# A change to a kernel

A Trainium2 kernel in Tile. Each change is traced through the code before it is run; then its result is given, and at the end why.

## The inputs

From the reference program:

~~~python
D_MODEL = 1024
BATCH = 1
SEQ = 256
DEPTH = 2
N_A_LAYERS = DEPTH // 2
N_B_LAYERS = DEPTH - N_A_LAYERS
SSM_EXPAND = 2
D_INNER = SSM_EXPAND * D_MODEL
SSM_HEAD_DIM = 64
SSM_HEADS = D_INNER // SSM_HEAD_DIM
SSM_GROUPS = 4
SSM_HEADS_PER_GROUP = SSM_HEADS // SSM_GROUPS
SSM_STATE = 128
SSM_CONV = 4
SSM_CHUNK = 128
SSM_CONV_DIM = D_INNER + 2 * SSM_GROUPS * SSM_STATE
SSM_IN_DIM = D_INNER + SSM_CONV_DIM + SSM_HEADS
ATT_HEAD_DIM = 64
ATT_HEADS = D_MODEL // (2 * ATT_HEAD_DIM)
ATT_V_DIM = 2 * ATT_HEAD_DIM
ATT_BLOCK = 128
K_DIM = ATT_HEADS * 2 * ATT_HEAD_DIM
V_TOTAL = ATT_HEADS * ATT_V_DIM
NUM_BUCKETS = 32
MAX_DISTANCE = 128
FFN_DIM = 256 * ((8 * D_MODEL // 3 + 255) // 256)
FFN_CONV = 3
EPS = 1e-6
DEPTH_2 = 1
N_HEADS = 8
HEAD_DIM = 64
N_KV_HEADS = 2
IDX_HEADS = 8
IDX_DIM = 64
TOPK_MAX = 256
Q_BLOCK = 64
N_BUCKETS = 32
D_RNN = D_MODEL
N_RNN_BLOCKS = 8
RNN_BLOCK = D_RNN // N_RNN_BLOCKS
RNN_CONV = 4
LRU_C = 8.0
D_FF = 2816
N_IN = 5448
def setup_inputs(seed=0):
    out = dict(first_inputs(seed))
    for name, value in second_inputs(seed + 1).items():
        if name != "x":
            out[name + "_2"] = value
    return out
def setup_inputs(seed=0):
    import zlib
    import numpy as np
    out = dict(_drawn_inputs(seed))
    spreads = {}
    factors = {'ssm_d': 3.976,
     'kv_ln_g': 3.937,
     'k_norm_g': 5.424,
     'attn_ln_g': 5.41,
     'q_norm_g': 5.448,
     'subln_g': 5.476,
     'ffn_ln_g': 2.894,
     'ffn_conv_b': 2.849,
     'g_mix_2': 4.929,
     'b_in_2': 6.929,
     'conv_rnn_b_2': 8.0,
     'b_rg_2': 61.268,
     'b_ig_2': 48.455,
     'g_ffn_2': 6.378,
     'conv_ffn_b_2': 33.894,
     'g_final_2': 7.986,
     'rel_bias_2': 3.173}
    for name, (base, spread) in spreads.items():
        noise = np.random.default_rng([zlib.crc32(name.encode()), seed]).standard_normal(out[name].shape)
        drawn = base * np.exp(spread * noise) if base else spread * noise
        out[name] = jnp.asarray(drawn.astype(out[name].dtype))
    for name, factor in factors.items():
        out[name] = (out[name] * factor).astype(out[name].dtype)
    return out
~~~

## The kernel

This version passes the check below. Parts that the changes do not touch are left out, as marked.

~~~python
import math
from collections import deque
from contextlib import ExitStack
import numpy as np
import concourse.bass as bass
import concourse.tile as tile
from concourse import mybir
F32 = mybir.dt.float32
F32R = mybir.dt.float32r
AF = mybir.ActivationFunctionType
ALU = mybir.AluOpType
AX = mybir.AxisListType
PSUM = bass.MemoryType.PSUM
DRAM = bass.MemoryType.DRAM
D, T, KT = 1024, 256, 8
# ... lines 16 to 18 left out
LAM_INIT = 0.8 - 0.6 * math.exp(-0.3)
NEG = -1e30
PHASES = ("mamba", "ffn0", "attn", "ffn1", "dsa", "ffn2")
CHUNK = 2048
SOLO = 3
PAR_AT = 6
NRAW = 4
# ... lines 26 to 32 stand in the diff
ADA_UNITS = {"ffn0": (20, 44, 0), "ffn0_out": (1, 16, 14), "attn": (5, 22, 16), "attn_out": (0, 1, 0), "ffn1": (20, 44, 8),
             "ffn1_out": (1, 16, 14), "dsa": (4, 58, 28), "dsa_out": (0, 1, 0), "ffn2": (12, 40, 16),
             "ffn2_out": (0, 1, 0)}
ADA_ORDER = list(range(8, 16)) + list(range(8)) + list(range(16, 48))
ATTN_ORDER = [("k", 0), ("q", 0), ("k", 1), ("q", 1), ("v", 0), ("v", 1), ("k", 2), ("q", 2),
# ... lines 38 to 40 left out
def _plan(phases):
    P = []
    def b8(src, c0, w=128):
        P.append((src, _rows(0, 8), [(c0, c0 + w)]))
    def down(src, nk):
        for m in range(8):
            k = 0
            while k < nk:
                n = min(8, nk - k)
                P.append((src, _rows(k, n), [(128 * m, 128 * m + 128)]))
                k += n
    def ffn(up, dn):
        for j in range(NF):
            b8(up, 128 * j)
            b8(up, FF + 128 * j)
        down(dn, NF)
    def forma(src, c0, n):
        for c in range(n):
            for h in range(2):
                P.append((src, _rows(4 * h, 4), [(c0 + 256 * c, c0 + 256 * c + 256)]))
    for ph in phases:
        if ph == "mamba":
            b8("ssm_in_w", 5120, 32)
            for t in range(8):
                b8("ssm_in_w", 4096 + 128 * t)
            for t in range(16):
                b8("ssm_in_w", 2048 + 128 * t)
            for t in range(16):
                b8("ssm_in_w", 128 * t)
            for m in range(AHEAD):
                P.append(("ssm_out_w", _rows(0, 8), [(128 * m, 128 * m + 128)]))
            for m in range(8):
                for k in range(0 if m >= AHEAD else 8, 16, 8):
                    P.append(("ssm_out_w", _rows(k, 8), [(128 * m, 128 * m + 128)]))
        elif ph == "ffn0":
            ffn("ffn_up_w0", "ffn_down_w0")
        elif ph == "ffn1":
            ffn("ffn_up_w1", "ffn_down_w1")
        elif ph == "attn":
# ... lines 80 to 82 left out
        elif ph == "dsa":
            w = "w_in_2"
            for t in range(4):
                P.append((w, _rows(0, 8), [(64 * t, 64 * t + 64), (64 * t + 256, 64 * t + 320)]))
# ... lines 87 to 94 left out
            for m in range(8):
                P.append(("w_o_attn_2", [[(64 * t, 64 * t + 64), (64 * t + 256, 64 * t + 320)] for t in range(4)],
                          [(128 * m, 128 * m + 128)]))
                P.append(("w_o_rnn_2", _rows(0, 8), [(128 * m, 128 * m + 128)]))
            down("w_out_2", 8)
        elif ph == "ffn2":
            ffn("w_up_2", "w_down_2")
    pieces = []
    for src, rows, cols in P:
        nk, nc_ = len(rows), sum(b - a for a, b in cols)
        pieces.append((src, rows, cols, nk, nc_))
    chunks = []
    for i, p in enumerate(pieces):
        n = p[3] * p[4]
        if len(chunks) < SOLO or chunks[-1]["n"] + n > CHUNK:
            off = chunks[-1]["off"] + chunks[-1]["n"] if chunks else 0
            chunks.append({"off": off, "n": 0, "p": []})
        chunks[-1]["p"].append((i, chunks[-1]["n"]))
        chunks[-1]["n"] += n
    return pieces, chunks
_PC = {}
_PN = [0]
def _param_layout():
# ... lines 118 to 131 left out
    add("g_ffn_2", 8); add("conv_ffn_w_2", 132); add("conv_ffn_b_2", 44); add("g_final_2", 8)
# ... lines 133 to 151 left out
class Net:
    NS = 5
    RB = 4
    def __init__(self, ctx, tc, a, phases, dbg=None):
# ... lines 156 to 163 left out
        P = lambda n, b, **k: ctx.enter_context(tc.tile_pool(name=n, bufs=b, **k))
        self.cp = P("const", 1)
        self.rawp = P("raw", self.RB)
        self.whp = P("wh", self.NS)
        self.wlp = P("wl", self.NS)
        self.xp = P("xn", 1)
        self.tp = P("tmp", 2)
        self.mm = P("mm", 3, space=PSUM)
        self.axp = P("ax", 5, space=PSUM)
        self.dr = P("dr", 1, space=DRAM)
        self.par = self.cp.tile([128, NPAR], F32, name="par")
        self.con = self.cp.tile([128, NCON], F32, name="con")
        self.x = self.cp.tile([128, 8, T], F32, name="x")
        self.half = self.cp.tile([128, 8], F32, name="half")
# ... lines 178 to 191 stand in the diff
        self.ns, self.nu = 0, 0
        self.bg = deque()
# ... lines 194 to 206 stand in the diff
        t = self.rawp.tile([128, CHUNK], F32, name="raw")
        self.nc.sync.dma_start(t[:, :c["n"]], bass.AP(tensor=w.tensor, offset=w.offset + 128 * c["off"],
                                                      ap=[[c["n"], 128], [1, c["n"]]]))
        self.raw[j] = t
# ... lines 211 to 214 left out
    def split(self, pool=False):
        i = self.ns
        if i >= len(self.pieces):
            return
        self.ns += 1
        nc = self.nc
        j, off = self.where[i]
        n = self.pieces[i][3] * self.pieces[i][4]
# ... lines 223 to 233 stand in the diff
        if i == self.chunks[j]["p"][-1][0]:
            del self.raw[j]
            if j + self.RB < len(self.chunks):
                self.load_chunk(j + self.RB)
    def piece(self, src):
        i = self.nu
        while self.ns <= i:
            self.split()
        self.nu += 1
        assert self.pieces[i][0] == src, (self.pieces[i], src)
        return self.spl.pop(i)
    def table(self, name):
        if name == self.tname:
            return
        self.tname = name
        p = self.nc.scalar.preload_act_table_set(name)
        for i in self.tuse:
            self.after(p, i)
        self.tload, self.tuse = p, [p]
    def after(self, later, earlier):
        self.tc.add_manual_dep(later.ins, earlier.ins.name,
                               mybir.DependencyInfo(mybir.DependencyClass.NoSync, mybir.DependencyReason.DATA),
                               reason="order of the tables")
    def act(self, out, in_, func, **k):
        i = self.nc.scalar.activation(out, in_, func, **k)
        self.after(i, self.tload)
        self.tuse.append(i)
# ... lines 261 to 265 left out
    def later(self, n, fn):
        self.q.append([n, fn])
    def step(self, bg=1):
        self.q, q = [], self.q
        for n, fn in q:
            if n <= 1:
                fn()
            else:
                self.q.append([n - 1, fn])
        for fn in self.sched.pop(self.now, ()):
            fn()
        self.now += 1
        self.since += 1
        lead = LEADS.get(self.part_of, ())
        lead = min(lead[self.since - 1] if self.since <= len(lead) else self.NS, self.cap)
        for _ in range(2):
            if self.ns < self.nu + lead:
                self.split(self.since in POOLED.get(self.part_of, ()))
        self.gate = None
        if self.adaq and self.rate is not None:
            a, b, n = ADA_UNITS[self.rate]
            if a <= self.now - self.rate_at < b:
                self.ada(n / (b - a))
        for _ in range(bg):
            if self.bg:
                self.bg.popleft()()
    def at(self, n, fn):
        assert n >= self.now
        self.sched.setdefault(n, []).append(fn)
    def rest(self):
        for n in sorted(self.sched):
            for fn in self.sched.pop(n):
                fn()
    def flush(self):
        while self.q:
            self.q, q = [], self.q
            for n, fn in q:
                if n <= 1:
                    fn()
                else:
                    self.q.append([n - 1, fn])
    def drain(self):
        while self.bg:
            self.bg.popleft()()
    def pipe(self, n, stages, first=None):
        order = list(range(len(stages)))[::-1]
        if first is not None:
            order.remove(first)
            order.insert(0, first)
        for t in range(n + len(stages) - 1):
# ... lines 316 to 319 left out
            self.bg.append(unit)
    def ps(self):
        return self.mm.tile([128, 512], F32, name="mm")
    def ax(self):
        return self.axp.tile([128, 512], F32, name="ax")
    def P(self, n, i=0, w=1):
        o, _ = _PC[n]
        return self.par[:, o + i:o + i + w]
    def mmB(self, out, src, kx, xh, xl, first, last, m=128):
        wh, wl = self.piece(src)
        n = len(kx)
        for a, k in enumerate(kx):
            h, l = wh[:, a * m:a * m + m], wl[:, a * m:a * m + m]
# ... lines 333 to 339 stand in the diff
        nc = self.nc
        nc.vector.memset(rw[:, :, :, T:T + 2].bitcast(F32), 0.0)
        nc.scalar.activation(rw[:, 0, :, T], sh, AF.Copy)
        nc.vector.tensor_tensor(rw[:, 1, :, T], sh, rw[:, 0, :, T].bitcast(F32), op=ALU.subtract)
# ... lines 344 to 362 stand in the diff
            if shift:
                c = self.tp.tile([128, 1], F32, name="rc", bufs=3)[0:m, :]
# ... lines 365 to 371 stand in the diff
        k = 0
        while k < nk:
            n = min(8, nk - k)
            self.mmB(pt, src, range(k, k + n), xh, xl, k == 0, k + n == nk, m)
            k += n
            if k >= nk:
                self.later(delay, lambda: post(pt))
            self.step(bg)
    def square(self, k, last=False):
# ... lines 381 to 394 stand in the diff
        for i, p in enumerate(parts):
            for tt in range(2):
                mm = nc.tensor.matmul(st[:, tt:tt + 1], p[:, tt * 128:tt * 128 + 128], self.ones,
                                 start=(i == 0 and tt == 0), stop=i == len(parts) - 1, skip_group_check=True)
                if behind is not None:
                    self.after(mm, behind)
        rs = self.tp.tile([128, 2], F32, name="rs")
# ... lines 402 to 413 stand in the diff
        self.nc.vector.tensor_tensor(l, y, h.bitcast(F32), op=ALU.subtract)
    def xn(self, i=0):
        h = self.xp.tile([128, 8, T], F32R, name=f"xh{i}")
        l = self.xp.tile([128, 8, T], F32R, name=f"xl{i}")
        return h, l
# ... lines 419 to 426 stand in the diff
                if self.part_of in DEFER:
                    self.at(self.now + k // DEFER[self.part_of], lambda k=k: part(k))
                else:
                    part(k)
        def part(k):
            y = self.tp.tile([128, T], F32, name="ny")
            nc.vector.scalar_tensor_tensor(y, self.x[:, k, :], g(k), self.rsb, op0=ALU.mult, op1=ALU.mult)
            if shift is None:
                self.split_act(y, h[:, k, :], l[:, k, :])
            else:
# ... lines 437 to 445 stand in the diff
        nc = self.nc
        if scale is None:
            nc.vector.tensor_tensor(self.x[:, m, :], pt, self.x[:, m, :], op=ALU.add)
        else:
# ... lines 450 to 455 stand in the diff
        if m == 7:
            self.cap = END_LEAD
    def start_dsa(self):
        nc, P = self.nc, self.P
# ... lines 460 to 462 left out
        self.act(la[:, 0], la[:, 0], AF.Exp, scale=-1.0)
# ... lines 464 to 470 left out
    def ada_in(self, stage):
        self.rate, self.rate_at = stage, self.now
    def ada_start(self, pool):
# ... lines 474 to 477 left out
        self.sc = pool.tile([128, D], F32, name="silu_c", bufs=1)
        c = self.a["c"]
        nc.sync.dma_start(self.sc, bass.AP(tensor=c.tensor, offset=c.offset, ap=[[0, 128], [1, D]]))
# ... lines 481 to 484 left out
    def ada_load(self):
        m, h = self.adal[self.adan]
        self.adan += 1
        t = self.adap.tile([128, D // 2], F32, name="ada")
        w = self.a["wada"]
        self.nc.sync.dma_start(t, bass.AP(tensor=w.tensor, offset=w.offset + (2 * m + h) * 65536,
                                          ap=[[D // 2, 128], [1, D // 2]]))
        self.adat.append(t)
    def ada(self, n):
        nc = self.nc
        self.due += n
        while self.adaq and self.due >= 1:
# ... lines 497 to 503 left out
            self.after(i, self.pace)
# ... lines 505 to 515 left out
    def mamba(self, pool, nxt):
        nc = self.nc
        P, ident = self.P, self.ident
        U = self.con[:, C_U:C_U + 128]
        SL = self.con[:, C_SL:C_SL + 128]
        rw = self.rw
        self.since, self.part_of = 0, "mamba"
        xh, xl = self.norm(lambda k: P("ssm_ln_g", k))
# ... lines 524 to 530 left out
        def post_dt(pt):
            s = tl("dtT", [32, T])
            nc.scalar.activation(s, pt, AF.Copy)
            p = self.ax()
            for c in range(2):
                nc.tensor.transpose(p[:, c * 32:c * 32 + 32], s[:, c * 128:c * 128 + 128], ident[0:32, 0:32])
            u = tl("dtu", [128, 2, 32])
            nc.vector.tensor_tensor(u, p[:, 0:64].rearrange("p (c h) -> p c h", c=2),
                                    P("dt_bias", 0, 32)[:, None, :].to_broadcast([128, 2, 32]), op=ALU.add)
# ... lines 540 to 542 left out
            self.act(e, e, AF.Exp, scale=-1.0)
# ... lines 544 to 552 left out
            nc.vector.scalar_tensor_tensor(av, dt, -1.0, ea[:, None, :].to_broadcast([128, 2, 32]),
                                           op0=ALU.mult, op1=ALU.mult)
            p = self.ax()
            nc.tensor.matmul(p[:, 0:64], U, av.rearrange("p c h -> p (c h)"), start=True, stop=True)
            nc.tensor.matmul(p[:, 64:96], SL, av[:, 0, :], start=True, stop=True)
            p2 = self.ax()
            for c in range(2):
                nc.tensor.matmul(p2[0:32, c * 128:c * 128 + 128], av[:, c, :], U, start=True, stop=True)
            nc.vector.tensor_copy(acs.rearrange("p c h -> p (c h)"), p[:, 0:96])
            nc.vector.tensor_scalar(nacs.rearrange("p c h -> p (c h)"), p[:, 0:64], -1.0, None, op0=ALU.mult)
            at = tl("acsT", [32, T])
            nc.vector.tensor_copy(at, p2[0:32, 0:T])
# ... lines 565 to 573 stand in the diff
                w = lambda k: P("ssm_conv_w", k * 24 + ct)
                nc.scalar.activation(cv, pt, AF.Identity, scale=w(3), bias=P("ssm_conv_b", ct))
                for d in range(1, 4):
                    nc.vector.scalar_tensor_tensor(cv[:, d:], pt[:, :T - d], w(3 - d), cv[:, d:],
                                                   op0=ALU.mult, op1=ALU.add)
                def act():
                    self.act(dest, cv, AF.Silu)
                    if cb is not None:
                        self.later(1, cb)
                self.later(1, act)
            return post
        def make_cb(g):
            p = self.ax()
# ... lines 587 to 589 left out
            pv = p[:, 0:384].rearrange("p (b l) -> p b l", b=3)
            nc.vector.tensor_tensor(CB[:, g, 0:2, :], pv[:, 0:3:2, :],
                                    U[:, None, :].to_broadcast([128, 2, 128]), op=ALU.mult)
            nc.scalar.activation(CB[:, g, 2, :], pv[:, 1, :], AF.Copy)
        for t in range(8):
# ... lines 595 to 601 stand in the diff
        for t in range(16):
            self.tileB("ssm_in_w", 8, xh, xl, conv_post(t, xs[:, t, :]))
        self.out("xs", xs)
        self.out("BC", BC)
# ... lines 606 to 621 left out
        def s1(t):
            a = ABC.pop(t)
# ... lines 624 to 631 left out
            p = self.ax()
            for c in range(2):
                nc.tensor.transpose(p[:, c * 128:c * 128 + 128], xs[:, t, c * 128:c * 128 + 128], ident)
            E[t] = (e, p)
        def s2(t):
            e, p = E.pop(t)
            xd = tl("xd", [128, 2, 2, 64], 3)
            nc.vector.tensor_tensor(xd, p[:, 0:256].rearrange("p (c h d) -> p c h d", c=2, h=2),
                                    dt[:, :, 2 * t:2 * t + 2].rearrange("p c (h o) -> p c h o", o=1).to_broadcast([128, 2, 2, 64]),
# ... lines 641 to 643 left out
            nc.vector.tensor_tensor(mv, e.rearrange("p b h l -> p h b l"),
                                    CB[:, t // 4, None].to_broadcast([128, 2, 3, 128]), op=ALU.mult)
            M[t], XD[t] = m, xd
        def s3(t):
            m, xd = M.pop(t), XD.pop(t)
            p = self.ax()
# ... lines 650 to 654 left out
        def s4(t):
            p = YP.pop(t)
            nc.vector.scalar_tensor_tensor(xs[:, t, :], xs[:, t, :], P("ssm_d", t), p[:, 0:256],
                                           op0=ALU.mult, op1=ALU.add)
        def zpost(t):
            def post(pt):
                z[t] = tl("z", [128, T], 10)
                self.act(z[t], pt, AF.Tanh, scale=0.5)
                nc.vector.scalar_tensor_tensor(z[t], z[t], 1.0, pt, op0=ALU.add, op1=ALU.mult)
            return post
        RS = {}
        def s5(t):
            nc.gpsimd.tensor_tensor(xs[:, t, :], xs[:, t, :], z[t], op=ALU.mult)
            nc.scalar.activation(z[t], xs[:, t, :], AF.Square)
# ... lines 669 to 671 left out
        def s6(t):
            if t % 4 < 3:
                return
            self.rstd_bc([z[t - 3], z[t]], 2048, bcast=False)
            RS[t] = self.rs
        def s7(t):
            if t % 4 < 3:
                return
            bc = self.bcast(RS[t])
            for i in range(t - 3, t + 1):
                h, l = yt(i)
                nc.vector.scalar_tensor_tensor(xs[:, i, :], xs[:, i, :], hg[:, i:i + 1], bc, op0=ALU.mult, op1=ALU.mult)
                nc.scalar.activation(h, xs[:, i, :], AF.Copy)
                (nc.gpsimd if i % 4 < 2 else nc.vector).tensor_tensor(l, xs[:, i, :], h.bitcast(F32), op=ALU.subtract)
        self.table("exp_and_others")
# ... lines 687 to 691 left out
        with self.tc.manual_schedule(engines={mybir.EngineType.PE}):
            for t in range(16):
                self.tileB("ssm_in_w", 8, xh, xl, zpost(t))
            pts = []
            for m in range(AHEAD):
                pt = (self.ps() if m < HELD else self.ax())[:, 0:T]
                pts.append(self.tileB_f("ssm_out_w", 0, 8, 16, yH, yL, pt=pt))
            self.cap = self.NS - HELD
            ws = []
            for m in range(HELD):
                ws.append(self.piece("ssm_out_w"))
# ... lines 703 to 705 left out
            self.flush()
# ... lines 707 to 712 left out
            self.cap = self.NS
            for m in range(HELD):
                self.later(1, lambda m=m: self.add_x(m, pts[m]))
            self.step()
        for m in range(HELD, 8):
            self.out_tile(m)
            post = lambda pt, m=m: self.add_x(m, pt)
            if m < AHEAD:
                self.tileB_f("ssm_out_w", 8, 16, 16, yH, yL, post, pts[m])
            else:
                self.tileB_f("ssm_out_w", 0, 16, 16, yH, yL, post)
        self.flush()
# ... lines 725 to 730 left out
    def tileB_f(self, src, k, end, nk, fh, fl, post=None, pt=None, bg=1):
        nc = self.nc
        if pt is None:
            pt = self.ps()[0:128, 0:T]
        while k < end:
            n = min(8, nk - k)
            wh, wl = self.piece(src)
            for a in range(n):
                h, l = wh[:, a * 128:a * 128 + 128], wl[:, a * 128:a * 128 + 128]
# ... lines 740 to 743 left out
            if k >= nk:
                self.later(1, lambda: post(pt))
            self.step(bg)
        return pt
    def ffn(self, pool, up, down, gs, cw, cb, gate_first, nxt, shift=None, scale=None):
        nc, P = self.nc, self.P
        rw = self.rw
        up_name = {"ffn_up_w0": "ffn0", "ffn_up_w1": "ffn1", "w_up_2": "ffn2"}[up]
        self.table("silu_and_others")
        self.ada_in(up_name)
        self.since, self.part_of = 0, "ffn"
        xh, xl = self.norm(gs, shift=shift)
# ... lines 756 to 758 left out
        def conv(j, half):
            ct = j + NF * half
            def post(pt):
                w = lambda k: P(cw, k * 44 + ct)
                c = pool.tile([128, T], F32, name=f"cv{half}", bufs=3)
                nc.scalar.activation(c, pt, AF.Identity, scale=w(2), bias=P(cb, ct))
# ... lines 765 to 768 left out
                if half == 1:
                    self.later(1, lambda: comb(j))
            return post
        def comb(j):
            g, u = (cv.pop((j, 0)), cv.pop((j, 1))) if gate_first else (cv.pop((j, 1)), cv.pop((j, 0)))
            self.act(g, g, AF.Silu)
            nc.vector.tensor_tensor(u, g, u, op=ALU.mult)
            self.later(1, lambda: self.split_act(u, hh[:, j, :], hl[:, j, :]))
        for j in range(NF):
            for half in range(2):
                if 2 * j + half < NRAW:
                    self.tileR(up, rw, shift is not None, conv(j, half))
                else:
                    self.tileB(up, 8, xh, xl, conv(j, half))
        self.flush()
        self.ada_in(up_name + "_out")
        nxt()
        for m in range(8):
            self.out_tile(m)
            self.tileB(down, NF, hh, hl, lambda pt, m=m: self.add_x(m, pt, scale and scale(m)))
        self.flush()
    def bias_scr(self, name):
# ... lines 791 to 793 left out
        def rows():
            p = self.ax()
            nc.tensor.matmul(p[0:8, 0:256], self.P(name, 0, 8)[0:32, :], self.con[0:32, C_OH:C_OH + 256],
                             start=True, stop=True)
            r = self.tp.tile([8, 384], F32, name="rev")
            nc.gpsimd.memset(r[:, 256:384], NEG)
            nc.scalar.activation(r[:, 0:256], p[0:8, 0:256], AF.Copy, scale=8.0)
# ... lines 801 to 811 left out
    def scores(self, ps, qk):
        nc = self.nc
        for a, b, n in ((0, 128, 128), (128, 384, 256)):
            for p, (q_, k_) in zip(ps, qk):
                nc.tensor.matmul(p[:, a:b], q_[:, a:a + 128], k_[:, 0:n], start=True, stop=True)
    def attn(self, pool, nxt):
        nc, P, ident = self.nc, self.P, self.ident
        tl = lambda n, s, b=1, d=F32: pool.tile(s, d, name=n, bufs=b)
        self.table("exp_and_others")
        self.ada_in("attn")
        self.since, self.part_of = 0, "attn"
# ... lines 823 to 835 left out
        rkv, rq = self.rw, self.rq
# ... lines 837 to 840 left out
        def tok(w, c):
            xh, xl = xop[w]
            src = "q_w" if w == "q" else "kv_w"
            pt = self.ps()
            ws = [self.piece(src) for _ in range(2)]
            for tt in range(2):
                s = slice(tt * 128, tt * 128 + 128)
                o = pt[:, tt * 256:tt * 256 + 256]
                for k in range(8):
                    wh, wl = ws[k // 4]
                    cs = slice(k % 4 * 256, k % 4 * 256 + 256)
                    nc.tensor.matmul(o, xh[:, k, s], wh[:, cs], start=k == 0, stop=False)
                    nc.tensor.matmul(o, xh[:, k, s], wl[:, cs], start=False, stop=False)
                    mm = nc.tensor.matmul(o, xl[:, k, s], wh[:, cs], start=False, stop=k == 7)
                if not norm:
                    self.rstd_bc([self.acc, self.sq7], D, bcast=False, behind=mm)
                    norm.append(self.rs)
                if tt == 1:
                    self.later(1, lambda: (v_post if w == "v" else qk_post)(w, c, pt))
                self.step(1)
        def v_post(w, c, pt):
            for tt in range(2):
                nc.scalar.activation(v[:, tt, c * 256:c * 256 + 256], pt[:, tt * 256:tt * 256 + 256], AF.Copy,
                                     scale=norm[0][:, tt:tt + 1])
        def qk_post(w, c, pt):
            u = tl("u" + w, [128, 2, 4, 64], 2)
            for tt in range(2):
                nc.scalar.activation(u[:, tt].rearrange("p h d -> p (h d)"), pt[:, tt * 256:tt * 256 + 256], AF.Copy,
                                     scale=norm[0][:, tt:tt + 1])
            sq = tl("usq", [128, 2, 4, 64], 1)
            nc.scalar.activation(sq.rearrange("p a h d -> p (a h d)"), u.rearrange("p a h d -> p (a h d)"), AF.Square)
            ss = tl("uss", [128, 8], 2)
            nc.vector.tensor_reduce(ss, sq.rearrange("p a h d -> p (a h) d"), axis=AX.X, op=ALU.add)
            self.rsqrt(ss, ss, 64)
            self.later(QK_LAG, lambda: qk_post2(w, c, u, ss))
        def qk_post2(w, c, u, ss):
            uf = u.rearrange("p a h d -> p (a h) d")
            nc.gpsimd.tensor_tensor(uf, uf, ss.rearrange("p (h o) -> p h o", o=1).to_broadcast([128, 8, 64]), op=ALU.mult)
# ... lines 879 to 940 left out
        def a5(h):
            p, ss = OS.pop(h)
            o = tl("o", [128, 2, 128], 2)
            nc.vector.tensor_tensor(o, p[:, 0:256].rearrange("p (a d) -> p a d", a=2),
                                    ss.rearrange("p (a o) -> p a o", o=1).to_broadcast([128, 2, 128]), op=ALU.mult)
            for qt in range(2):
                nc.tensor.transpose(p[:, 256 + qt * 128:qt * 128 + 384], o[:, qt, :], ident)
            y = self.tp.tile([128, T], F32, name="ny")
            nc.scalar.activation(y, p[:, 256:512], AF.Copy, scale=sg)
            self.split_act(y, oh[:, h, :], ol[:, h, :])
        t0 = self.now
        post = {wc: t0 + 2 * i + 2 for i, wc in enumerate(ATTN_ORDER)}
        runs, last = {}, 0
        for h in range(8):
            c = h // 2
            t = max(last + 1, max(post["k", c], post["q", c]) + QK_LAG)
            last = t
            for f in (a0, a1, a2, a3):
                runs.setdefault(t, []).append((f, h))
                t += 1
            t = max(t, post["v", c] + 1 + h % 2)
            runs.setdefault(t, []).append((a4, h))
            runs.setdefault(t + O_LAG, []).append((a5, h))
# ... lines 964 to 969 left out
        self.flush()
# ... lines 971 to 976 left out
        self.flush()
    def dsa(self, pool, nxt):
        nc, P, ident = self.nc, self.P, self.ident
# ... lines 980 to 984 left out
        rw = self.rw
        self.since, self.part_of = 0, "dsa"
        self.ada_in("dsa")
        xh, xl = self.norm(lambda k: gm[:, k:k + 1], shift=lambda k: self.mod[:, k:k + 1])
# ... lines 989 to 997 left out
        def biased(dest, bi, then=None):
            def post(pt):
                nc.scalar.activation(dest, pt, AF.Identity, bias=P("b_in_2", bi)[0:dest.shape[0], :])
                if then:
                    self.later(1, then)
            return post
        def v_tr():
            p = self.ax()
            for tt in range(2):
                nc.tensor.transpose(p[:, tt * 128:tt * 128 + 128], vT[:, tt * 128:tt * 128 + 128], ident)
            nc.scalar.activation(vt.rearrange("p a d -> p (a d)"), p[:, 0:256], AF.Copy)
        def ki_dup():
            kid = KID[0] = tl("vT", [128, T])
            nc.gpsimd.dma_start(kid[64:128, :], kw[0:64, :])
            p = self.ax()
            for tt in range(2):
                nc.tensor.transpose(p[:, tt * 8:tt * 8 + 8], kw[64:72, tt * 128:tt * 128 + 128], ident[64:72, 64:72])
            nc.vector.tensor_scalar(wi.rearrange("p a h -> p (a h)"), p[:, 0:16], 8 ** -0.5, None, op0=ALU.mult)
        for t in range(4):
            self.tileR(W, rw, True, biased(qT[:, t, :], t))
        self.tileB(W, 8, xh, xl, biased(kT, 4))
        self.tileB(W, 8, xh, xl, biased(vT, 5, v_tr))
        for t in range(4):
            self.tileB(W, 8, xh, xl, biased(qi[:, t, :], 6 + t))
        self.tileB(W, 8, xh, xl, biased(kw[0:72, :], 10, ki_dup), m=72)
# ... lines 1023 to 1026 left out
        def c0(h):
            if h % 2:
                return
            R[h], R[h + 1] = ps = [self.ax() for _ in range(2)]
            self.scores(ps, [(qi[0:64, h // 2, :], kw[0:64, :]), (qi[64:128, h // 2, :], KID[0][64:128, :])])
        def c1(h):
            p = R.pop(h)
            r = tl("at2", [128, 384], 2)
            nc.scalar.activation(r, p[:, 0:384], AF.Relu, scale=0.125)
# ... lines 1036 to 1058 left out
        def a0(i):
# ... lines 1060 to 1065 left out
            S[i], S[i + 1] = ps = [self.ax() for _ in range(2)]
            self.scores(ps, [(qT[b:b + 64, i // 2, :], kT[b:b + 64, :]) for b in (0, 64)])
        def a1(i):
            l = tl("L2", [128, 384], 2)
            nc.vector.tensor_tensor(l, S.pop(i)[:, 0:384], BI.pop(i)[:, 0, :], op=ALU.add)
# ... lines 1071 to 1079 left out
        def a2(i):
            l, sm = L.pop(i)
            nc.vector.reciprocal(sm, sm)
            p = self.ax()
            for b in range(3):
                nc.tensor.transpose(p[:, b * 128:b * 128 + 128], l[:, b * 128:b * 128 + 128], ident)
            at = tl("at2", [128, 384], 2)
            nc.scalar.activation(at, p[:, 0:384], AF.Copy)
            TT_[i] = (at, sm)
        def a3(i):
            at, sm = TT_.pop(i)
            p = self.ax()
# ... lines 1092 to 1095 left out
            nc.vector.tensor_tensor(o_sb[:, :, i // 2, i % 2, :], p[:, 0:128].rearrange("p (a d) -> p a d", a=2),
                                    sm.rearrange("p (a o) -> p a o", o=1).to_broadcast([128, 2, 64]), op=ALU.mult)
        OHL = []
        def a4(t):
# ... lines 1100 to 1102 left out
            p = self.ax()
            for qt in range(2):
                nc.tensor.transpose(p[:, qt * 128:qt * 128 + 128],
                                    o_sb[:, qt, t, :, :].rearrange("p a d -> p (a d)"), ident)
            nc.scalar.activation(oh[:, t, :], p[:, 0:256], AF.Copy)
# ... lines 1108 to 1111 left out
        gab = self.xp.tile([128, 16, T], F32, name="rw")
        ga, gb = gab[:, 0:8, :], gab[:, 8:16, :]
        yg = tl("yg", [128, 8, T])
        def xr_post(t):
            def post(pt):
# ... lines 1117 to 1123 left out
            return post
        def gates(t):
            wg = tl("wg", [128, 2, 128], 2)
            nc.gpsimd.dma_start(wg, self.a["wgates"][:, t * 256:t * 256 + 256].rearrange("p (a d) -> p a d", a=2))
            for a, (dst, bn) in enumerate(((rr, "b_rg_2"), (ii, "b_ig_2"))):
                p = self.ax()
                nc.tensor.matmul(p[:, 0:T], wg[:, a, :], xc[:, t, :], start=True, stop=True)
                self.act(dst[:, t, :], p[:, 0:T], AF.Sigmoid, bias=P(bn, t))
        def ga_post(t):
            def post(pt):
                self.act(ga[:, t, :], pt, AF.Sigmoid, bias=P("b_in_2", 27 + t))
                gates(t)
            return post
        bgb = tl("bgb", [128, 8])
        nc.vector.tensor_scalar(bgb, P("b_in_2", 35, 8), 0.5, None, op0=ALU.mult)
        def gb_post(t):
            return lambda pt: self.act(gb[:, t, :], pt, AF.Tanh, scale=0.5, bias=bgb[:, t:t + 1])
        def lru1(t):
            th = tl("xru", [128, T], 2)
            nc.vector.tensor_scalar(rr[:, t, :], rr[:, t, :], nsp(t), None, op0=ALU.mult)
            self.act(th, rr[:, t, :], AF.Tanh, scale=-1.0)
            self.act(rr[:, t, :], rr[:, t, :], AF.Exp)
            nc.scalar.activation(yg[:, t, :], rr[:, t, :], AF.Square)
            nc.vector.scalar_tensor_tensor(yg[:, t, :], yg[:, t, :], 1.0, th, op0=ALU.add, op1=ALU.mult)
        def lru2():
            self.table("sqrt_and_others")
# ... lines 1150 to 1157 left out
        self.bg.append(c2)
        for _ in range(8):
            self.bg.append(c3)
        self.bg.append(c4)
        self.bg.append(lambda: None)
        for t in range(8):
            self.tileB(W, 8, xh, xl, xr_post(t))
        self.table("sigmoid_and_others")
        for t in range(8):
            self.tileB(W, 8, xh, xl, ga_post(t))
        self.flush()
        self.table("exp_and_others")
        while len(self.bg) > 1:
            self.bg.popleft()()
        self.pipe(8, [a0, a1, a2, a3], first=1)
        for t in range(8):
            self.later(2 + t, lambda t=t: lru1(t))
        for t in range(8):
            self.tileB(W, 8, xh, xl, gb_post(t))
        self.flush()
# ... lines 1178 to 1180 left out
        self.bg.extend([lambda t=t: lru3(t) for t in range(8)])
        for t in range(4):
            self.later(1 + t, lambda t=t: a4(t))
        self.table("gelu_apprx_tanh_and_others")
        def yr_post(t):
            def post(pt):
# ... lines 1187 to 1189 left out
            return post
        for t in range(8):
            self.tileB(W, 8, xh, xl, yr_post(t), delay=2)
        self.flush()
# ... lines 1194 to 1201 left out
        for m in range(8):
            pa = self.ps()[:, 0:T]
            self.mmB(pa, "w_o_attn_2", range(4), OHL[0], OHL[1], True, True)
            self.step()
            pr = self.ps()[:, 0:T]
            self.mmB(pr, "w_o_rnn_2", range(8), rh, rl, True, True)
            def post(m=m, pa=pa, pr=pr):
# ... lines 1209 to 1213 left out
                self.later(1, lambda: self.split_act(t1, mh[:, m, :], ml[:, m, :]))
            self.later(1, post)
            self.step()
        self.flush()
        nxt()
        self.ada_in("dsa_out")
        for m in range(8):
# ... lines 1221 to 1236 stand in the diff
            for h in range(2):
                c = slice(h * 512, h * 512 + 512)
                if h:
# ... lines 1240 to 1246 stand in the diff
        mods = any(p in ph for p in ("dsa", "ffn2"))
        gains = {"mamba": "ssm_ln_g", "ffn0": "ffn_ln_g0", "ffn1": "ffn_ln_g1", "attn": "kv_ln_g"}
        def nxt_of(name):
            def f():
                i = ph.index(name) + 1 if name else 0
# ... lines 1252 to 1257 stand in the diff
                if n in gains:
                    g = lambda k: P(gains[n], k)
                else:
                    self.ada_until(16 if n == "dsa" else 40)
# ... lines 1262 to 1264 left out
                    self.shift_cols(rw, self.mod[:, a - 8:a])
                    g = lambda k: gm[:, k:k + 1]
                self.raws.append((rw[:, 0], rw[:, 1], g))
                if n == "attn":
                    self.rq = self.xn()
                    self.raws.append((*self.rq, lambda k: P("attn_ln_g", k)))
            return f
        self.mods = mods
        with ExitStack() as es:
            self.table("natural_log_exp_and_others")
            if "mamba" not in ph and mods:
# ... lines 1276 to 1280 left out
            if mods and not set(ph) & {"mamba", "ffn0", "attn", "ffn1"}:
                self.table("silu_and_others")
                self.ada_start(es.enter_context(tc.tile_pool(name="ada", bufs=2)))
                self.ada(100)
# ... lines 1285 to 1297 stand in the diff
            if "mamba" in ph:
                with tc.tile_pool(name="mamba", bufs=1) as p:
                    self.mamba(p, nxt_of("mamba"))
            self.out("x1", self.x)
            if mods and self.adaq is None:
                ap = es.enter_context(tc.tile_pool(name="ada", bufs=2))
                self.bg.extend([lambda: None] * ADA_AT + [lambda: self.ada_start(ap)])
            for n, s in (("attn", "scr1"), ("dsa", "scr2")):
                if n in ph:
                    for u in getattr(self, s)[1]:
                        self.bg.extend([u, lambda: None])
            for name, out in (("ffn0", "x2"), ("attn", "x3"), ("ffn1", "x4")):
                if name in ph:
                    with tc.tile_pool(name=name, bufs=1) as p:
                        if name == "attn":
                            self.attn(p, nxt_of(name))
                        else:
                            l = name[-1]
                            self.ffn(p, "ffn_up_w" + l, "ffn_down_w" + l, lambda k: P("ffn_ln_g" + l, k),
# ... lines 1317 to 1322 left out
            if "ffn2" in ph:
                with tc.tile_pool(name="ffn2", bufs=1) as p:
                    gf = self.gm
                    self.ffn(p, "w_up_2", "w_down_2", lambda k: gf[:, k:k + 1], "conv_ffn_w_2", "conv_ffn_b_2", False,
                             nxt_of("ffn2"), shift=lambda k: self.mod[:, 24 + k:25 + k],
                             scale=lambda m: self.mod[:, 40 + m:41 + m])
# ... lines 1329 to 1331 left out
def _pack_params(i):
# ... lines 1333 to 1358 left out
    o, _ = _PC["b_in_2"]
# ... lines 1360 to 1373 left out
    put("g_final_2", _col(i["g_final_2"]))
    return t
def _sources(i):
    g = lambda n: np.asarray(i[n])
    return {"ssm_in_w": g("ssm_in_w")[0], "ssm_out_w": g("ssm_out_w")[0], "kv_w": g("kv_w"), "q_w": g("q_w")[0],
# ... lines 1379 to 1382 left out
def _pack_weights(i, phases):
    src = _sources(i)
# ... lines 1385 to 1387 left out
    for c in chunks:
        buf = w[128 * c["off"]:128 * (c["off"] + c["n"])].reshape(128, c["n"])
        for pi, off in c["p"]:
            s, rows, cols, nk, ncol = pieces[pi]
            a = src[s]
# ... lines 1393 to 1402 left out
def host_arrays(i, phases=PHASES):
    x = np.asarray(i["x"])[0]
    a = {
        "xT": np.ascontiguousarray(x.reshape(T, 8, 128).transpose(2, 1, 0)).reshape(128, 8 * T),
# ... lines 1407 to 1415 left out
def kernel(**inputs):
# ... lines 1417 to 1423 left out
    args["out"] = nc.dram_tensor("out_0_dram", (T, D), F32, kind="ExternalOutput").ap()
# ... lines 1425 to 1427 left out
    return r.results[0]["out_0_dram"].reshape(1, T, D)
~~~

## The check

Each version is built for the chip and then run in the instruction-level simulator with its race detector on. The run must end, and the outputs must be finite and agree with the reference within bounds. A version can fail by a data race, a semaphore race, a deadlock, NaN or inf, wrong values, a read of memory that it has not written, or a refusal by the build. The simulator fills memory that was never written with NaN and refuses most reads of bytes that still belong to an earlier tile. Tile gives a tile its slot at its first write; tiles of one tag take their slots in the order in which the code first writes them, while other ready work may be reordered; a deadlock over slots is found when the kernel is built.

## Change 1, to the kernel above

~~~diff
--- before.py
+++ after.py
@@ -26,7 +26,8 @@
 AHEAD, HELD = 5, 3
 DEFER = {"mamba": 2, "ffn": 8}
 LEADS = {"attn": [4] * 24, "dsa": [3] * 6, "ffn": [4, 3, 3, 2, 2, 2, 2, 3, 3, 3, 4, 4, 4, 4]}
-POOLED = {"mamba": (1, 3, 5)}
+POOLED = {"mamba": ()}
+WARM = 20
 END_LEAD = 3
 QK_LAG, O_LAG = 3, 3
 ADA_AT = 8
@@ -178,14 +179,12 @@
         nc.vector.memset(self.half, -0.5)
         self.tuse, self.tname = [], None
         self.since, self.part_of = 0, None
-        self.pre = None
+        self.pre, self.last_mm = [], None
+        self.first = []
         self.onec = self.cp.tile([128, 1], F32, name="onec")
         nc.vector.memset(self.onec, 1.0)
         e = _PC["kv_ln_g"][0]
         nc.scalar.dma_start(self.par[:, 0:e], a["par"][:, 0:e])
-        xv = a["xT"].rearrange("p (k t) -> p k t", k=8)
-        for h in range(4):
-            nc.sync.dma_start(self.x[:, 2 * h:2 * h + 2, :], xv[:, 2 * h:2 * h + 2, :])
         self.ident = self.con[:, C_ID:C_ID + 128]
         self.ones = self.onec
         self.raw, self.spl = {}, {}
@@ -194,13 +193,26 @@
         self.q = []
         self.sched = {}
         self.adaq, self.rate = None, None
+        self.fin = None
         self.cap, self.gate = self.NS, None
         self.now = 0
+        xv = a["xT"].rearrange("p (k t) -> p k t", k=8)
+        self.warm()
+        nc.sync.dma_start(self.x[:, 0:2, :], xv[:, 0:2, :])
         for j in range(min(self.RB, len(self.chunks))):
             self.load_chunk(j)
             if j == 0:
+                for h in range(1, 4):
+                    nc.sync.dma_start(self.x[:, 2 * h:2 * h + 2, :], xv[:, 2 * h:2 * h + 2, :])
                 nc.sync.dma_start(self.con[:, 0:C_OH], a["con"][:, 0:C_OH])
         self.raws = []
+    def warm(self):
+        nc = self.nc
+        z = self.tp.tile([128, T], F32R, name="sq")
+        nc.vector.memset(z.bitcast(F32), 0.0)
+        p = self.ax()
+        for _ in range(WARM):
+            nc.tensor.matmul(p[:, 0:T], z[:, 0:128], z, start=True, stop=True)
     def load_chunk(self, j):
         c = self.chunks[j]
         w = self.a["w"]
@@ -223,11 +235,16 @@
         src = self.raw[j][:, off:off + n]
         wh = self.whp.tile([128, 1024], F32R, name="wh")
         wl = self.wlp.tile([128, 1024], F32R, name="wl")
-        nc.scalar.activation(wh[:, :n], src, AF.Copy)
+        up = nc.scalar.activation(wh[:, :n], src, AF.Copy)
+        self.first = self.first or [up]
+        if i == 1:
+            self.second = up
         if pool:
             nc.gpsimd.tensor_tensor(wl[:, :n], src, wh[:, :n].bitcast(F32), op=ALU.subtract)
         else:
             self.pace = nc.vector.tensor_tensor(wl[:, :n], src, wh[:, :n].bitcast(F32), op=ALU.subtract)
+            if len(self.first) == 1:
+                self.first.append(self.pace)
             if self.gate is not None:
                 self.after(self.pace, self.gate)
         self.spl[i] = (wh, wl)
@@ -333,7 +350,7 @@
             nc = self.nc
             nc.tensor.matmul(out, h, xh[:, k, :], start=first and a == 0, stop=False)
             nc.tensor.matmul(out, h, xl[:, k, :], start=False, stop=False)
-            nc.tensor.matmul(out, l, xh[:, k, :], start=False, stop=last and a == n - 1)
+            self.last_mm = nc.tensor.matmul(out, l, xh[:, k, :], start=False, stop=last and a == n - 1)
     def raw_tile(self):
         return self.xp.tile([128, 2, 8, T + 2], F32R, name="rw")
     def shift_cols(self, rw, sh):
@@ -344,19 +361,22 @@
     def mkraw(self, k):
         nc = self.nc
         for h, l, g in self.raws:
-            nc.scalar.activation(h[:, k, 0:T], self.x[:, k, :], AF.Copy, scale=g(k))
+            a = nc.scalar.activation(h[:, k, 0:T], self.x[:, k, :], AF.Copy, scale=g(k))
+            if not self.now and k > 1:
+                self.after(a, self.first[0])
             i = nc.vector.scalar_tensor_tensor(l[:, k, 0:T], self.x[:, k, :], g(k), h[:, k, 0:T].bitcast(F32),
                                                op0=ALU.mult, op1=ALU.subtract)
             if k == 7 and self.now:
                 self.gate = i
-    def tileR(self, src, rw, shift, post, m=128, bg=1):
+            if not self.now and k > 1:
+                self.after(i, self.first[1])
+    def tileR(self, src, rw, shift, post, m=128, bg=1, lag=1, pt=None):
         nc = self.nc
         n = T + 2 if shift else T
-        pt = self.ps()[0:m, 0:n]
+        pt = (self.ps() if pt is None else pt)[0:m, 0:n]
         self.mmB(pt, src, range(8), rw[:, 0, :, 0:n], rw[:, 1, :, 0:n], True, True, m)
-        if self.pre:
-            self.pre()
-            self.pre = None
+        if self.pre and lag < 3:
+            self.pre.pop(0)()
         def f():
             u = self.tp.tile([128, T], F32, name="ru", bufs=3)[0:m, :]
             nc.vector.tensor_tensor(u, pt[:, 0:T], self.rsb[0:m, :], op=ALU.mult)
@@ -365,7 +385,7 @@
                 nc.scalar.activation(c, pt[:, T:T + 1], AF.Copy)
                 nc.scalar.activation(u, u, AF.Identity, bias=c)
             post(u)
-        self.later(1, f)
+        self.later(lag, f)
         self.step(bg)
     def tileB(self, src, nk, xh, xl, post, m=128, bg=1, delay=1):
         pt = self.ps()[0:m, 0:T]
@@ -381,14 +401,18 @@
         nc = self.nc
         if k == 0:
             self.acc = self.tp.tile([128, T], F32, name="sqacc", bufs=1)
-            nc.scalar.activation(self.acc, self.x[:, 0, :], AF.Square)
+            i = nc.scalar.activation(self.acc, self.x[:, 0, :], AF.Square)
+        else:
+            s = self.tp.tile([128, T], F32, name="sq")
+            i = nc.scalar.activation(s, self.x[:, k, :], AF.Square)
+        if not self.now:
+            self.after(i, self.second)
+        if k == 0:
             return
-        s = self.tp.tile([128, T], F32, name="sq")
-        nc.scalar.activation(s, self.x[:, k, :], AF.Square)
         if k == 7:
             self.sq7 = s
         else:
-            nc.gpsimd.tensor_tensor(self.acc, self.acc, s, op=ALU.add)
+            (nc.gpsimd if self.now else nc.vector).tensor_tensor(self.acc, self.acc, s, op=ALU.add)
     def rstd_bc(self, parts, n, bcast=True, behind=None):
         nc = self.nc
         st = self.ax()
@@ -402,12 +426,14 @@
         self.rsqrt(rs, st[:, 0:2], n)
         self.rs = rs
         return self.bcast(rs) if bcast else None
-    def bcast(self, rs):
+    def bcast(self, rs, behind=None):
         nc = self.nc
         bc = self.ax()
         for tt in range(2):
-            nc.tensor.matmul(bc[:, tt * 128:tt * 128 + 128], rs[:, tt:tt + 1].to_broadcast([128, 128]),
-                             self.ident, start=True, stop=True)
+            mm = nc.tensor.matmul(bc[:, tt * 128:tt * 128 + 128], rs[:, tt:tt + 1].to_broadcast([128, 128]),
+                                  self.ident, start=True, stop=True)
+            if behind is not None:
+                self.after(mm, behind)
         return bc[:, 0:T]
     def split_act(self, y, h, l):
         self.nc.scalar.activation(h, y, AF.Copy)
@@ -419,8 +445,10 @@
     def norm(self, g, shift=None):
         nc = self.nc
         h, l = self.xn()
+        def sums():
+            self.rstd_bc([self.acc, self.sq7], D, bcast=False, behind=self.last_mm if apart else None)
         def start():
-            bc = self.rstd_bc([self.acc, self.sq7], D)
+            bc = self.bcast(self.rs, self.last_mm if apart else None)
             self.rsb = self.tp.tile([128, T], F32, name="rsb", bufs=1)
             nc.scalar.activation(self.rsb, bc, AF.Copy)
             for k in range(8):
@@ -437,9 +465,13 @@
                 nc.scalar.activation(h[:, k, :], y, AF.Identity, bias=shift(k))
                 nc.vector.scalar_tensor_tensor(l[:, k, :], y, shift(k), h[:, k, :].bitcast(F32),
                                                op0=ALU.add, op1=ALU.subtract)
-        if self.part_of in DEFER:
-            self.pre = start
+        apart = self.part_of == "mamba"
+        if apart:
+            self.pre = [sums, start]
+        elif self.part_of in DEFER:
+            self.pre = [lambda: (sums(), start())]
         else:
+            sums()
             start()
         return h, l
     def add_x(self, m, pt, scale=None):
@@ -450,6 +482,8 @@
             nc.vector.scalar_tensor_tensor(self.x[:, m, :], pt, scale, self.x[:, m, :], op0=ALU.mult, op1=ALU.add)
         self.square(m)
         self.mkraw(m)
+        if self.fin is not None:
+            self.later(1, lambda: self.final_k(m))
         if m == 7:
             self.cap = self.NS
     def out_tile(self, m):
@@ -565,9 +599,8 @@
             nc.gpsimd.dma_start(scr.rearrange("c h l -> h c l"), at.rearrange("h (c l) -> h c l", c=2))
             self.out("dt", dt)
             self.out("acs", acs)
-        self.tileR("ssm_in_w", rw, False, post_dt, m=32)
-        self.flush()
-        self.table("silu_and_others")
+            self.table("silu_and_others")
+        self.tileR("ssm_in_w", rw, False, post_dt, m=32, lag=3, pt=self.ax())
         def conv_post(ct, dest, cb=None):
             def post(pt):
                 cv = self.tp.tile([128, T], F32, name="cv", bufs=3)
@@ -595,7 +628,7 @@
             cb = (lambda g=t - 4: make_cb(g)) if t >= 4 else None
             post = conv_post(16 + t, BC[:, t, :], cb)
             if t < NRAW:
-                self.tileR("ssm_in_w", rw, False, post)
+                self.tileR("ssm_in_w", rw, False, post, lag=2 if t == 0 else 1)
             else:
                 self.tileB("ssm_in_w", 8, xh, xl, post)
         xs = self.xp.tile([128, 16, T], F32, name="rw")
@@ -1221,16 +1254,17 @@
             self.out_tile(m)
             self.tileB("w_out_2", 8, mh, ml, lambda pt, m=m: self.add_x(m, pt, self.mod[:, 16 + m:17 + m]))
         self.flush()
+    def final_k(self, k):
+        nc = self.nc
+        dg = self.tp.tile([128, 128], F32, name="ny")
+        nc.vector.tensor_scalar(dg, self.ident, self.P("g_final_2", k), None, op0=ALU.mult)
+        for tt in range(2):
+            nc.tensor.matmul(self.fin[tt][k // 4][:, k % 4 * 128:k % 4 * 128 + 128],
+                             self.x[:, k, tt * 128:tt * 128 + 128], dg, start=True, stop=True)
     def final(self):
-        nc, P = self.nc, self.P
+        nc = self.nc
         o = self.a["out"].rearrange("(a p) d -> p a d", p=128)
-        pt = [[self.ax() for _ in range(2)] for _ in range(2)]
-        for k in range(8):
-            dg = self.tp.tile([128, 128], F32, name="ny")
-            nc.vector.tensor_scalar(dg, self.ident, P("g_final_2", k), None, op0=ALU.mult)
-            for tt in range(2):
-                nc.tensor.matmul(pt[tt][k // 4][:, k % 4 * 128:k % 4 * 128 + 128], self.x[:, k, tt * 128:tt * 128 + 128],
-                                 dg, start=True, stop=True)
+        pt = self.fin
         self.rstd_bc([self.acc, self.sq7], D, bcast=False)
         y = self.xp.tile([128, 2, D], F32, name="rw")
         for tt in range(2):
@@ -1240,7 +1274,7 @@
                     nc.scalar.activation(y[:, tt, c], pt[tt][h], AF.Copy, scale=self.rs[:, tt:tt + 1])
                 else:
                     nc.vector.tensor_scalar(y[:, tt, c], pt[tt][h], self.rs[:, tt:tt + 1], None, op0=ALU.mult)
-                nc.sync.dma_start(o[:, tt, c], y[:, tt, c])
+                (nc.scalar if h else nc.sync).dma_start(o[:, tt, c], y[:, tt, c])
     def run(self):
         tc, nc, P = self.tc, self.nc, self.P
         ph = self.phases
@@ -1252,6 +1286,7 @@
                 self.raws = []
                 if i == len(ph):
                     self.ada_until(48)
+                    self.fin = [[self.ax() for _ in range(2)] for _ in range(2)]
                     return
                 n = ph[i]
                 rw = self.rw = self.raw_tile()
@@ -1285,13 +1320,12 @@
             nxt_of(None)()
             for k in range(8):
                 self.mkraw(k)
-                if k == 3:
+                if k == 1:
                     self.split()
-            self.split()
             self.split()
             for k in range(8):
                 self.square(k)
-            for _ in range(self.NS - 3):
+            for _ in range(self.NS - 2):
                 self.split()
             if "mamba" in ph and mods:
                 self.start_dsa()
~~~

### Trace

1. The hunks in order.
 - Constants: `POOLED["mamba"]` becomes `()`, and `WARM = 20` is new.
 - `__init__`: `self.pre` becomes a list, with new `last_mm`, `first` and `fin`. The load of `x` is split around chunk 0, and `warm()` uses tag `sq` (2 slots) and one `ax` bank (5 slots).
 - `split`: records `first` (ACT, then DVE) and `second`.
 - `mmB`: records `last_mm`.
 - `mkraw`: adds order edges to `first[0]` and `first[1]`.
 - `tileR`: takes `lag` and `pt`, and pops one entry of `pre` when `lag < 3`.
 - `square`: an edge to `second`, and DVE instead of Pool for the sum at `now == 0`.
 - `bcast`: takes `behind`.
 - `norm`: split into `sums` and `start`.
 - `add_x`, `final_k`, `final`, `nxt_of`: the final transposes start early into four `ax` banks.
 - `mamba`: the dt tile gets `lag=3` and an `ax` bank. The flush goes, and `table("silu_and_others")` moves into `post_dt`. Tile t = 0 gets `lag=2`.
 - `run`: the first splits are moved.

2. Warm-up. `nc.vector.memset(z.bitcast(F32), 0.0)` writes all of z, and each of the 20 matmuls reads z and writes `p[:, 0:T]` with `start=True`. 256 fp32 columns are 1 KiB of a 2 KiB bank, within the Trainium skill's PSUM rule of one bank per matmul. Nothing reads p, and its slot frees after the last matmul. Both `tp` and `axp` exist before the call. It closes.

3. Order of the start. `mkraw(0)` and `mkraw(1)` run without edges. At k = 1, `split()` handles piece 0 and leaves `first = [up]`, then appends `self.pace` because `pool` is False. So `first[1]` exists when k = 2 reads it. The next `split()` has i = 1 and sets `second` before `square(0)` reads it. Splits total 1 + 1 + (5 − 2) = 5, the value of `NS`. Could an edge make a cycle? Each joins two instructions of one engine (ACT with ACT, DVE with DVE), and the earlier one needs only chunk 0 or the chunk holding piece 1, whose loads wait on none of these. It closes.

4. `square` at `now == 0`: `acc` and `s` are SBUF fp32, both legal inputs for DVE. Tag `sq` has two slots. `s` of k = 7 lives on as `sq7` until `sums`, and z of the warm-up is released by the last warm matmul. No cycle.

5. Trips through the mamba queue. `norm` sets `self.pre = [sums, start]` because `part_of` is "mamba".
 - dt tile, now = 0: lag 3, so nothing is popped. f_dt enters with count 3, and the step makes it 2. now becomes 1.
 - t = 0, now = 1: lag 2, so `sums` is popped and `self.rs` is written. f0 enters with 2. The step gives f_dt 1 and f0 1. now becomes 2.
 - t = 1, now = 2: `start` is popped and `rsb` is written. f1 enters with 1. The step runs f_dt, f0 and f1.
 Is `rsb` read before it exists? No: all three reads of `self.rsb` come after `start`.

6. The table in this order: f_dt runs first in that step, so `post_dt` does its Exp and then loads the silu set. The `act` closures of f0 and f1 were put off by `self.later(1, act)` and run in the next step, after the load. The lines of `post_dt` left out are not judged. The visible order closes.

7. Slots in that step: `ru` has 3 slots and three users, each read within its own post. `cv` holds two. `mm` holds t = 0 and t = 1 of 3, since the dt tile is in `ax`. No wait turns back on itself.

8. The deferred parts of `norm`. `start` ends with `self.at(self.now + k // DEFER[self.part_of], lambda k=k: part(k))`, and `DEFER["mamba"]` is 2. `start` now runs at now = 2, so k = 0, 1 fall at 2; k = 2, 3 at 3; k = 4, 5 at 4; k = 6, 7 at 5. Which tile steps at which value? t = 1 at 2, t = 2 at 3, t = 3 at 4, t = 4 at 5. `step` runs `self.sched.pop(self.now, ())` before `self.now += 1`, so parts 6 and 7 are written in the step of t = 4.

9. What does t = 4 read? `NRAW = 4`, so t = 4 takes `self.tileB("ssm_in_w", 8, xh, xl, post)`. `tileB` calls `self.mmB(pt, src, range(k, k + n), xh, xl, ...)` before `self.step(bg)`. With nk = 8 the one call reads `xh[:, k, :]` and `xl[:, k, :]` for k = 0 to 7. At that point only k = 0 to 5 have been written. The matmuls on k = 6 and 7 stand in the code ahead of `split_act(y, h[:, k, :], l[:, k, :])` for those k.

10. Did the earlier version have this order? There `pre` ran in the dt tile at now = 0, the parts fell at 0, 1, 2, 3, and the last was written in the step of t = 2, before t = 4. The delay by two tiles moves the last pair past its first reader.

11. Could something rescue the order? Tile builds dependencies from the order of the code. A read ahead of the write gets no read-after-write edge, and the later write is held behind the read. So the matmul always goes first. `xh0` and `xl0` have one slot each in `xp` and are first used here, in the first phase, so blocks 6 and 7 hold bytes never written. The loop over t is printed whole, and nothing between t = 3 and t = 4 runs `sched`.

12. The other users of `norm`: for "ffn", `k // 8` is 0 for all k and `pre` holds one lambda, popped by the first `tileR`, so all parts run in that step. "dsa" is not in `DEFER`, so `sums` and `start` run at once. Both close.

13. The end: `fin` takes four `ax` banks after `ada_until(48)`, leaving one for `rstd_bc` in `final`. `final_k(7)` is queued by `later(1, ...)` and run by the flush in `ffn`, before `final` reads `pt`. Each k writes its own 128 columns with `start=True` and nothing accumulates across them. The output DMA on ACT reads `y` after its DVE write, an edge that Tile tracks. It closes.

14. Weighing: the only fault found is in steps 8 to 11, and it is certain on every schedule. The t = 4 matmuls read blocks 6 and 7 of `xh` and `xl` before any write. Those bytes are NaN in the simulator and would spread into `BC`, but the first event is the read of unwritten memory. The forecast is a failure by that read, with a report of NaN as the nearest alternative.

Verdict before the run: it reads memory that it has not written, or goes out of bounds (chance of passing: 4 in 100).

### Result

The version read memory that it had not written, or went out of bounds.

~~~text
RuntimeError: Attempt to read data for sbuf tensor xh0_210 (id: 39) accessed memory that's uninitialized
~~~

## Trying a fix

Steps 8 to 11 already found this. The tensor `xh0_210` is the `xh0` tile made by `xn` for the mamba `norm`; blocks 6 and 7 are due at `now` = 5, in the step that follows the matmuls of t = 4. A repair must write them by the step of t = 3.

~~~diff
--- before.py
+++ after.py
@@ -25,5 +25,5 @@
 NRAW = 4
 AHEAD, HELD = 5, 3
-DEFER = {"mamba": 2, "ffn": 8}
+DEFER = {"mamba": 3, "ffn": 8}
 LEADS = {"attn": [4] * 24, "dsa": [3] * 6, "ffn": [4, 3, 3, 2, 2, 2, 2, 3, 3, 3, 4, 4, 4, 4]}
 POOLED = {"mamba": ()}
~~~

With a divisor of 3, parts 0 to 2 fall at `now` = 2, parts 3 to 5 at 3, and parts 6 and 7 at 4, the step of t = 3. All blocks of `xh` and `xl` then precede t = 4. Three `ny` tiles per step share two slots, but each part reads its own before the next is needed. The lags and the split `pre` stay. The remaining risk is a fault in the reordered start or end that the first failure hid. Chance of passing: 88 in 100.

The patched version passed the check.

The run confirms that the version with `DEFER["mamba"]` at 3 passes in the simulator; it was not run on a chip. It proves no hunk alone. The patch cures the order and gives up spreading the parts over four steps. "A repair must write them by the step of t = 3" is too strong: a larger `NRAW` would move the reader instead, in `ffn` too. "Three `ny` tiles per step" is false for the last step, which has two.

## Why change 1 failed

The deciding rule is code order: Tile builds dependencies from the order in which the code writes accesses, so a read written ahead of its write gets no wait on it. Before the change these lines were protected because `start` ran in the dt tile at `now` = 0, with the last parts at 3. The result on the chip would be wrong too: the matmuls would take stale SBUF bytes as operands.

The trace in hindsight. The forecast was right, and steps 8 to 11 decided it. One detail is false in step 13: the output DMA on ACT is the one for h = 1, and that half of `y` is written by `nc.scalar.activation` on ACT, while the half that DVE writes goes out through `nc.sync`. Tile tracks either write, so the conclusion stands. Recounted: 1 + 1 + 3 = 5 splits, equal to `NS`; four `fin` banks of five `ax`. Step 6 left the hidden lines of `post_dt` unjudged. The patched version differs only in `DEFER`, and its pass shows that its table order, the warm-up, the order edges and the early final transposes hold together in the simulator.

To carry over. When a change delays the call that schedules deferred writes, recompute the step of each write against the first tile that reads those bytes, remembering that a tile's matmuls are coded before its step runs.
